# A change to a kernel

A Trainium2 kernel in raw Bass. Each change is traced through the code before it is run; then its result is given, and at the end why.

## The inputs

From the reference program:

~~~python
D_MODEL = 1024
BATCH = 1
SEQ = 256
DEPTH = 1
DEC_BATCH = 8
DEC_SEQ = 8
PAST_LEN = 2048
PAGE_SIZE = 128
HEAD_DIM = 64
MIX_WIDTH = D_MODEL
CONV_CH = MIX_WIDTH // 4
CONV_K = 31
NSA_HEADS = MIX_WIDTH // 2 // HEAD_DIM
NSA_KV_HEADS = max(1, NSA_HEADS // 4)
GQA_GROUP = NSA_HEADS // NSA_KV_HEADS
CMP_BLOCK = 64
SEL_BLOCK = 64
N_SEL = 16
WINDOW = 512
Q_BLOCK = 64
FORCE_SCORE = 1e4
RET_HEADS = MIX_WIDTH // 4 // HEAD_DIM
RET_CHUNK = 128
N_EXPERTS = 32
TOP_K = 4
D_FF = D_MODEL
SWIGLU_LIMIT = 7.0
SWIGLU_ALPHA = 1.702
MOE_BLOCK = 128
PLE_DIM = 256
DEEPNORM_ALPHA = (2 * DEPTH) ** 0.25
DEEPNORM_BETA = (8 * DEPTH) ** -0.25
LN_EPS = 1e-5
NEG_INF = -1e30
TINY = 1e-30
COL_CONV = 2 * CONV_CH
COL_Q = NSA_HEADS * HEAD_DIM
COL_KV = 6 * NSA_KV_HEADS * HEAD_DIM
COL_GATE = 3 * NSA_HEADS
COL_RET = 4 * RET_HEADS * HEAD_DIM
IN_COLS = COL_CONV + COL_Q + COL_KV + COL_GATE + COL_RET
kernel_name = 'hybrid_conv_nsa_retention_moe_decoder_step'
~~~

The reference program's inputs, by name, type and shape:

~~~text
x_prompt: float32 [1, 256, 1024]
x_sample: float32 [8, 8, 1024]
p_prompt: float32 [1, 1, 256, 256]
p_sample: float32 [1, 8, 8, 256]
cache_nsa_kv: float32 [1, 160, 128, 4, 2, 64]
cache_win_kv: float32 [1, 8, 512, 2, 2, 64]
state_ret: float32 [1, 8, 4, 64, 64]
state_conv: float32 [1, 8, 30, 256]
page_table: int32 [8, 16]
w_in: float32 [1, 1024, 2840]
w_out: float32 [1, 1024, 1024]
conv_w: float32 [1, 31, 256]
conv_b: float32 [1, 256]
conv_ln_g: float32 [1, 256]
conv_ln_b: float32 [1, 256]
ret_norm_g: float32 [1, 256]
ln1_g: float32 [1, 1024]
ln1_b: float32 [1, 1024]
w_router: float32 [1, 1024, 32]
b_router: float32 [1, 32]
w_up: float32 [1, 32, 1024, 2048]
b_up: float32 [1, 32, 2048]
w_down: float32 [1, 32, 1024, 1024]
b_down: float32 [1, 32, 1024]
w_ple: float32 [1, 256, 1024]
w_plg: float32 [1, 1024, 1024]
ln2_g: float32 [1, 1024]
ln2_b: float32 [1, 1024]
~~~

## The kernel

This version passes the check below. Parts that the changes do not touch are left out, as marked.

~~~python
import math
F = 4
D, NPR, NB, TS = 1024, 256, 8, 8
NSM = NB * TS
NT = NPR + NSM
KT = D // 128
HD, HEADS, KV, GQ = 64, 8, 2, 4
PAST, PAGE = 2048, 128
NPG = PAST // PAGE
WIN = 512
RH, CC, CK = 4, 256, 31
NE, TOPK, FF, PLE = 32, 4, 1024, 256
# ... lines 13 to 15 left out
HALF = CAP // 2
# ... lines 17 to 19 left out
MT = [128, 128, 64]
SPACED = [4 + 5 * k for k in range(6)]
TQ, TCK, TSK, TWK, TRQ, TRK, TA, TG, TCV, TSV, TWV, TGATE, TRV, TRG = 0, 4, 5, 6, 7, 9, 11, 13, 15, 16, 17, 18, 19, 21
NTILE = 23
def const_layout():
# ... lines 25 to 29 left out
    for group in (sizes, late):
        at = 0
# ... lines 32 to 39 left out
def constants():
# ... lines 41 to 54 left out
    b2, g, i, t = r // 64, r // 32 % 2, r // 8 % 4, r % 8
# ... lines 56 to 62 left out
    same = (q[None, :] // 8 == q[:, None] // 8) & (ds >= 0)
    put("dmask_s", np.stack([np.where(same, np.exp(lg[h] * np.maximum(ds, 0)), 0) for h in range(RH)], 1))
    hp = p // 64
# ... lines 66 to 93 left out
    dc = np.where(dc >= 0, dc, far)
    put("distcmp", np.stack([dc[:128], dc[128:]], 1))
    return early, retention
def jobs():
    out = [("proj", j) for j in range(NTILE)]
    out += [(w, m) for m in range(3) for w in ("rowsA", "rowsB", "rowsC", "rowsD")]
# ... lines 100 to 112 stand in the diff
            out += [("ps", (n + 1) // 4, (n + 1) % 4), ("ps", (n + 1) // 4, (n + 1) % 4 + 4)]
        if n >= 1:
            out += [("po", (n - 1) // 4, (n - 1) % 4)]
        if n < 8:
            out += [("ppt", n // 4, n % 4), ("ppt", n // 4, n % 4 + 4)]
    for c in range(3):
        out += [("att", c, 0), ("att", c, 1), ("ro", c, 0), ("ro", c, 1)]
# ... lines 120 to 128 left out
def build(nc, A, O):
# ... lines 130 to 133 left out
    ALU, ACT, AX = mybir.AluOpType, mybir.ActivationFunctionType, mybir.AxisListType.X
    MUL, ADD, SUB, MAXOP = ALU.mult, ALU.add, ALU.subtract, ALU.max
    JOB = jobs()
    LAY, NCONST, NLATE, LATE = const_layout()
    TE, VE, SE, GE = nc.tensor, nc.vector, nc.scalar, nc.gpsimd
    ctx = ExitStack()
    with ctx:
        def sem(name):
            return ctx.enter_context(nc.semaphore(name))
        def many(name, n):
            return [sem(f"{name}{k}") for k in range(n)]
        SLOT = 2048
        YCOLS = 2 * D + 3 * 128
        SIZE = 52960 - 8 * SLOT - YCOLS
        early_part = ctx.enter_context(nc.sbuf_tensor("early", [128, 8 * SLOT], f32))
        y_part = ctx.enter_context(nc.sbuf_tensor("y_part", [128, YCOLS], f32))
# ... lines 150 to 157 left out
        psum = ctx.enter_context(nc.psum_tensor("psum", [128, 8, 512], f32))
# ... lines 159 to 167 left out
            def take(self, *dims):
                a = self.of[:, self.at:self.at + math.prod(dims)]
                self.at += math.prod(dims)
                assert self.at <= self.end, (dims, self.at, self.end)
                return split(a, dims)
# ... lines 173 to 180 left out
        sel_slot = [slots01[:, 0], slots01[:, 1], slots23[:, 0], slots23[:, 1], cmp_slot[:, 0], cmp_slot[:, 1],
# ... lines 182 to 189 left out
        uT = Cut(U0, C0).take(NTILE, NT)
# ... lines 191 to 196 left out
        er = Cut(0, YCOLS, y_part)
        kvR, gateR = er.take(3, 6, 128), er.take(3, 24)
        rvR, rgR, rkR = rc.take(3, 256), rc.take(3, 256), rc.take(3, 256)
        xT = Cut(M0, X0).take(KT, NT)
        mixT = Cut(M0, X0).take(KT, NT)
# ... lines 202 to 204 left out
        win = xc.take(4, 2, 512)
        PT = xc.take(22, 128)
        assert xc.at <= X0 + 3072 + 4096
        xc.at = X0 + 3072 + 4096
        convP, convS, convY = xc.take(2, CK - 1 + NPR), xc.take(2, NB, CK - 1 + TS), xc.take(2, NT)
        vecs = xc.take(3, CC)
        cm, vcr = xc.take(NB, 2, 32), xc.take(2, 128)
        pc2 = Cut(X0, X0 + 3072 + 4096)
        Sp, PTp = pc2.take(4, 2, 256), pc2.take(4, 4, 128)
        pcT, vcp = pc2.take(16, 128), pc2.take(128)
        pcs = pc2.take(16, 4)
        v_wide = Cut(X0, X0 + 2048).take(RH, NB, 64)
        sm = xc
        cmp_p = sm.take(2, 4)
        pcm, pgc, score, score2, score3 = sm.take(32), sm.take(32), sm.take(40), sm.take(40), sm.take(40)
        selb, st = sm.take(32), sm.take(32)
        gsig, gs, gtmp = sm.take(3, 24), sm.take(4, 3), split(PT[:, 0, 0:96], (4, 24))
        mx, nmx, sums, fac = sm.take(4), sm.take(4), sm.take(4), sm.take(4)
        t8a, t8b = sm.take(8), sm.take(8)
        mxp, nmxp, sump, facp = sm.take(4, 2), sm.take(4, 2), sm.take(4, 2), sm.take(4, 2)
        mc8, sc8 = sm.take(16), sm.take(16)
# ... lines 226 to 231 stand in the diff
        retR, convR, sig = ru.take(3, 256), ru.take(3, 256), ru.take(3, 256)
        conv_t = Cut(C0 - NPR, C0).take(NPR)
        assert ru.at <= C0 - NPR and su.at <= C0 - NPR
        acc = Cut(U0, C0).take(3, D)
        h = Cut(U0 + 3 * D, C0).take(3, D)
        ln = Cut(R0, M0).take(2, D)
# ... lines 238 to 279 left out
        bank_full, bank_free = many("bank_full", 8), many("bank_free", 8)
        const_in, late_in, x_in, ids_in = sem("const_in"), sem("late_in"), sem("x_in"), sem("ids_in")
        w_in_here, cmp_here, sel_here = many("w_in_here", 4), many("cmp_here", 2), many("sel_here", NB)
        batch_means = sem("batch_means")
        conv_in, vec_in, wout_in, plg_in, ple_in = sem("conv_in"), sem("vec_in"), sem("wout_in"), sem("plg_in"), sem("ple_in")
        sin_in, xrow_in, ln1_in, ln2_in, moe_in = sem("sin_in"), sem("xrow_in"), sem("ln1_in"), sem("ln2_in"), sem("moe_in")
        vnew_in = sem("vnew_in")
        conv_e, conv_ready = sem("conv_e"), sem("conv_ready")
# ... lines 288 to 294 stand in the diff
        ret_e, ret_done, convn_in, conv_sig, mix_ready = sem("ret_e"), sem("ret_done"), sem("convn_in"), sem("conv_sig"), sem("mix_ready")
        states_ready = sem("states_ready")
        h_ready, top_ready, top_exp, sig_e = sem("h_ready"), sem("top_ready"), sem("top_exp"), sem("sig_e")
        mask_ready, G_ready, items_ready, rank_ready = sem("mask_ready"), sem("G_ready"), sem("items_ready"), sem("rank_ready")
        w_here, up_used, down_used = many("w_here", 12), sem("up_used"), sem("down_used")
        h_stored, slots_clear, entries_in, flat_ready = sem("h_stored"), sem("slots_clear"), sem("entries_in"), sem("flat_ready")
        slots_full, xg_clear, xg_here = sem("slots_full"), sem("xg_clear"), sem("xg_here")
        x_turned, x_ready = sem("x_turned"), sem("x_ready")
        hu_ready, hu_turned, turned_read, g_ready, e_ready, act_ready = sem("hu_ready"), sem("hu_turned"), sem("turned_read"), sem("g_ready"), sem("e_ready"), sem("act_ready")
        gates_ready = sem("gates_ready")
        listed_ready = sem("listed_ready")
        slots_here, low_ready, out_full, out_read = sem("slots_here"), sem("low_ready"), sem("out_full"), sem("out_read")
        wo_shifted = sem("wo_shifted")
        sum_ready, square_ready, var2_ready, std2_ready, y_mean = sem("sum_ready"), sem("square_ready"), sem("var2_ready"), sem("std2_ready"), sem("y_mean")
        y_stored, var_ready, std_ready = sem("y_stored"), sem("var_ready"), sem("std_ready")
        y_ready, y_out = sem("y_ready"), sem("y_out")
        rows_out, states_out, wincopy_out, conv_out = sem("rows_out"), sem("states_out"), sem("wincopy_out"), sem("conv_out")
        dve_step, act_step, pool_step, dve_loop, dve_tail = sem("dve_step"), sem("act_step"), sem("pool_step"), sem("dve_loop"), sem("dve_tail")
        def bank(job):
            return JOB[job] % 8
        def ps(job):
            return psum[:, bank(job), :]
        def full(eng, job):
            eng.wait_ge(bank_full[bank(job)], JOB[job] // 8 + 1)
        def freed(eng, job):
            eng.wait_ge(bank_free[bank(job)], JOB[job] // 8 + 1)
        def open_bank(pe, job):
            if JOB[job] >= 8:
                pe.wait_ge(bank_free[bank(job)], JOB[job] // 8)
        def steps(eng, s, start=0):
            n = [0]
            def seen(ins):
                n[0] += 1
                ins.then_inc(s, 1)
                eng.wait_ge(s, start + n[0])
# ... lines 330 to 347 left out
        def window_load(eng, b):
            eng.dma_start(win[:, b % 4], A["windows"][b]).then_inc(sel_here[b], 16)
        @block.sync
        def _(sp):
# ... lines 352 to 364 left out
            sp.wait_ge(batch_means, NB)
# ... lines 366 to 389 left out
            def load_up(e, k):
                src = up[e, k] if isinstance(e, int) else up[bass.ds(e, 1), k].rearrange("e p n -> (e p) n")
                sp.dma_start(chunk_in[k], src).then_inc(w_here[k], 16)
            def load_down(e, c):
                dst = chunk_in[8 + c].rearrange("p (a n) -> p a n", a=2)
                src = down[e, c] if isinstance(e, int) else down[bass.ds(e, 1), c].rearrange("e p a n -> (e p) a n")
                sp.dma_start(dst, src).then_inc(w_here[8 + c], 16)
# ... lines 397 to 449 left out
        def _(pe):
            def mm(out, lhsT, rhs, start, stop):
                return TE.matmul(out, lhsT, rhs, start=start, stop=stop, skip_group_check=True)
            def turn(out, in_):
                return TE.transpose(out, in_, ident[0:in_.shape[0], 0:in_.shape[0]])
            def close(ins, job):
                ins.then_inc(bank_full[bank(job)], 1)
            def tok(m):
                return slice(m * 128, m * 128 + MT[m])
# ... lines 459 to 484 left out
            half = [slice(b2 * 64, b2 * 64 + 64) for b2 in range(2)]
# ... lines 486 to 503 left out
            def sample_scores(p):
                for c in range(6):
                    job = ("sw", p, c)
                    open_bank(pe, job)
                    for b2 in range(2):
                        b = 2 * p + b2
                        pe.wait_ge(sel_here[b], 16 * (NPG + 1))
                        if c == 0:
                            last = mm(ps(job)[half[b2], :], Qbd[:, b], win[:, b % 4, 0], True, True)
                        elif c == 1:
                            mm(ps(job)[half[b2], 0:64], Qbd[:, b], uT[:, TWK, NPR:NT], True, True)
                            last = mm(ps(job)[half[b2], 64:128], Qbd[:, b], uT[:, TSK, NPR:NT], True, True)
                        else:
# ... lines 517 to 531 stand in the diff
            sample_values(0)
            for p in range(4):
# ... lines 534 to 540 stand in the diff
                    else:
                        turn(ps(job)[:, 0:128], S[:, 2560:2688])
# ... lines 543 to 548 stand in the diff
                open_bank(pe, ("o", p))
                freed(pe, ("vc", p))
# ... lines 551 to 575 stand in the diff
                    open_bank(pe, job)
                    gp = slice(g * 64, g * 64 + 64)
                    for i in range(4):
# ... lines 579 to 585 stand in the diff
                    job = ("pct", qi, g)
                    open_bank(pe, job)
                    for k in range(4):
                        last = turn(ps(job)[0:4, k * 128:k * 128 + 128], pcs[:, 8 * qi + 4 * g + k])
                    close(last, job)
            def prompt_turn(n):
                qi, i = n // 4, n % 4
                for g in range(2):
# ... lines 594 to 597 left out
                    for b2 in range(2):
                        for k in range(qi + 1):
                            c = (b2 * (qi + 1) + k) * 128
                            last = turn(ps(job)[:, c:c + 128], Sp[:, m % 4, b2, k * 128:k * 128 + 128])
                    close(last, job)
            def prompt_output(n):
                qi, i = n // 4, n % 4
# ... lines 605 to 618 stand in the diff
            for qi in range(2):
                for g in range(2):
                    freed(pe, ("pct", qi, g))
# ... lines 622 to 628 stand in the diff
                    prompt_turn(n)
            def head(hh):
                return slice((hh % 2) * 64, (hh % 2) * 64 + 64)
# ... lines 632 to 643 stand in the diff
                if c == 2:
# ... lines 645 to 659 stand in the diff
                    pe.wait_ge(kd_ready, c + 1)
                    for hh in range(RH):
                        last = mm(ps(job)[head(hh), (hh // 2) * 64:(hh // 2) * 64 + 64], kd[:, hh * 64:hh * 64 + 64],
                                  rvR[:, c, hh * 64:hh * 64 + 64], True, True)
                    close(last, job)
                if c == 0:
                    pe.wait_ge(pool_step, CONV_STEPS)
                job = ("cv", c)
                open_bank(pe, job)
                for k in range(2):
# ... lines 670 to 682 stand in the diff
                for hh in (2 * hp, 2 * hp + 1):
                    last = mm(ps(job)[head(hh), :], kd[0:64, hh * 64:hh * 64 + 64], v_wide[0:64, hh], True, True)
                close(last, job)
            pe.wait_ge(ple_in, 32)
            for m in range(3):
                for c in range(2):
                    job = ("ple", m, c)
                    open_bank(pe, job)
                    for k in range(2):
                        last = mm(ps(job)[0:MT[m], :], pT[:, k, tok(m)], w_ple[:, k, c * 512:c * 512 + 512], k == 0, k == 1)
                    close(last, job)
            for m in range(3):
                job = ("mx", m)
                open_bank(pe, job)
                pe.wait_ge(mix_ready, m + 1)
                for k in range(4):
                    src = (convR if k < 2 else retR)[0:MT[m], m, (k % 2) * 128:(k % 2) * 128 + 128]
                    last = turn(ps(job)[:, k * 128:k * 128 + MT[m]], src)
# ... lines 701 to 707 stand in the diff
            def mixed_out(m):
                freed(pe, ("mx", m))
                if m == 2:
                    job = ("wo", m, 0)
                    open_bank(pe, job)
                    for k in range(KT):
                        for c in range(2):
                            last = mm(ps(job)[half[c], :], mixT[:, k, tok(m)], w_out[:, k, c * 512:c * 512 + 512], k == 0, k == KT - 1)
# ... lines 716 to 783 left out
            for m in range(3):
                for c in range(2):
                    job, at = ("bd", m, c), NE * ((2 * m + c) % 3)
# ... lines 787 to 844 left out
            def item(i, begin, end):
# ... lines 846 to 869 left out
                pe.wait_ge(x_ready, i + (1 if end == NE else 2))
# ... lines 871 to 929 left out
        def _(act):
            seen = steps(act, act_step)
            def root(n, v):
                act.wait_ge(var_ready, n + 1)
                SE.activation(v, v, ACT.Sqrt).then_inc(std_ready, 1)
            def take(job, *pairs):
                full(act, job)
                for dst, src in pairs:
                    last = SE.activation(dst, src, ACT.Copy)
                last.then_inc(bank_free[bank(job)], 1)
# ... lines 940 to 948 left out
            for j in range(NTILE):
                full(act, ("proj", j))
                scale = 0.125 if j in (TQ, TQ + 1, TQ + 2, TQ + 3, TRK, TRK + 1) else 1.0
                SE.activation(uT[:, j], ps(("proj", j))[:, 0:NT], ACT.Copy, scale=scale).then_inc(bank_free[bank(("proj", j))], 1)
# ... lines 953 to 956 left out
            SE.activation(uT[:, TG:TG + 2], uT[:, TG:TG + 2], ACT.Sigmoid).then_inc(conv_e, 1)
            for m in range(3):
                M = MT[m]
                b = ps(("rowsB", m))
                take(("rowsB", m), (kvR[0:M, m, 4:6], b[0:M, 0:256].rearrange("p (a b) -> p a b", a=2)),
                     (gateR[0:M, m], b[0:M, 256:280]))
                freed(act, ("rowsB", m))
                SE.activation(gsig[0:M, m], gateR[0:M, m], ACT.Sigmoid).then_inc(gsig_ready, 1)
                take(("rowsD", m), (rkR[0:M, m], ps(("rowsD", m))[0:M, 0:256]))
            freed(act, ("rowsA", 2))
            full(act, ("rowsD", 2))
            act.wait_ge(conv_ready, 1)
            act.dma_start(Vnew[0:64], kvR[0:64, 2, 5]).then_inc(vnew_in, 16)
            act.dma_start(Vnew[64:128], kvR[0:64, 2, 3]).then_inc(vnew_in, 16)
            def exp_s(p, n):
                a, b = ((0, 576), (576, 2688))[n]
# ... lines 973 to 989 stand in the diff
                for q in (0, 2, 4):
                    take(("pt", p, q), (PT[:, 4 * q:4 * q + 4], ps(("pt", p, q)).rearrange("p (a b) -> p a b", a=4)))
            full(act, ("o", 3))
            take(("pcv",), (vcp[0:4], ps(("pcv",))[0:4, 0:128]))
            act.wait_ge(pc_max, 1)
            SE.activation(pcs, pcs, ACT.Exp).then_inc(pc_exp, 1)
            def soften(m):
                Kq = 128 * (m // 8 + 1)
                for b2 in range(2):
                    act.wait_ge(p_max, 2 * m + b2 + 1)
                    SE.activation(Sp[:, m % 4, b2, 0:Kq], Sp[:, m % 4, b2, 0:Kq], ACT.Exp, bias=nmxp[:, m % 4, b2:b2 + 1],
                                  accum_out=sump[:, m % 4, b2:b2 + 1]).then_inc(p_exp, 1)
            def scale_p(m):
                act.wait_ge(p_fac, m + 1)
                Kq = 128 * (m // 8 + 1)
# ... lines 1005 to 1021 left out
            SE.activation(sig[:, 0:2], rgR[:, 0:2], ACT.Sigmoid).then_inc(ret_e, 1)
            SE.activation(sig[0:64, 2], rgR[0:64, 2], ACT.Sigmoid).then_inc(ret_e, 1)
# ... lines 1024 to 1027 left out
            for m in range(3):
# ... lines 1029 to 1031 left out
                SE.activation(sig[0:M, m], convR[0:M, m], ACT.Sigmoid).then_inc(conv_sig, 1)
# ... lines 1033 to 1047 left out
            SE.activation(sg[0:64, 0:512], ps(("wo", 2, 0))[64:128], ACT.Copy).then_inc(wo_shifted, 1)
# ... lines 1049 to 1053 left out
            for m in range(3):
                M = MT[m]
                act.wait_ge(top_ready, m + 1)
                SE.activation(g4[0:M, m], top8[0:M, m, 0:4], ACT.Exp, bias=neg_top[0:M, m:m + 1], accum_out=gsum[0:M, m:m + 1]).then_inc(top_exp, 1)
            def squash_gate(m):
                M = MT[m]
                for c in range(2):
# ... lines 1061 to 1064 left out
                    SE.activation(sg[0:M, 0:512], ps(job)[0:M], ACT.Sigmoid).then_inc(bank_free[bank(job)], 1)
            def rows_copy(i):
                act.wait_ge(x_turned, i + 1)
                SE.activation(x_sb.rearrange("p (a k) n -> p a (k n)", a=2), psum[:, 6:8, :], ACT.Copy).then_inc(x_ready, 1)
            def last_squash():
# ... lines 1070 to 1073 left out
                SE.activation(sg[0:64, 512:D], ps(job)[64:128], ACT.Sigmoid).then_inc(bank_free[bank(job)], 1)
# ... lines 1075 to 1081 left out
            def hidden_copy(i, many_slots):
                with act.If(many_slots > 0):
                    act.wait_ge(up_used, i * 8 + 8)
                    SE.activation(hidden.rearrange("p g (b n) -> p (g b) n", b=2), psum[:, 0:4, :], ACT.Copy).then_inc(hu_ready, 1)
                with act.If(many_slots < 1):
                    act.wait_ge(up_used, i * 8 + 8)
                    SE.activation(hidden[:, 0].rearrange("p (b n) -> p b n", b=2), psum[:, 0:2, :], ACT.Copy).then_inc(hu_ready, 1)
# ... lines 1089 to 1098 left out
            def squash(i, many_slots):
                with act.If(many_slots > 0):
                    act.wait_ge(g_ready, i + 1)
                    SE.activation(act_sb, gg, ACT.Sigmoid, scale=SALPHA).then_inc(e_ready, 1)
                with act.If(many_slots < 1):
                    act.wait_ge(g_ready, i + 1)
                    SE.activation(act_sb[:, :, 0:HALF], gg[:, :, 0:HALF], ACT.Sigmoid, scale=SALPHA).then_inc(e_ready, 1)
# ... lines 1106 to 1127 left out
            def statistics():
                for m in range(3):
# ... lines 1130 to 1132 left out
                    SE.activation(spare, acc[0:M, m], ACT.Copy, scale=-1.0 / D, accum_out=mean).then_inc(y_mean, 1)
                    act.wait_ge(y_mean, m + 1)
                    SE.activation(spare, acc[0:M, m], ACT.Square, bias=mean, accum_out=y_sq[0:M, m:m + 1]).then_inc(square_ready, 1)
                    act.wait_ge(var2_ready, m + 1)
                    SE.activation(y_std[0:M, m:m + 1], y_sq[0:M, m:m + 1], ACT.Sqrt).then_inc(std2_ready, 1)
# ... lines 1138 to 1148 left out
        def _(dve):
            seen = steps(dve, dve_step)
            def take(job, *pairs):
                full(dve, job)
                for dst, src in pairs:
                    last = VE.tensor_copy(dst, src)
                last.then_inc(bank_free[bank(job)], 1)
                freed(dve, job)
# ... lines 1157 to 1188 left out
            for k in range(2):
                last = VE.tensor_tensor(convS[:, k, :, CK - 1:], uT[:, TA + k, NPR:NT].rearrange("p (b t) -> p b t", t=TS),
                                        uT[:, TG + k, NPR:NT].rearrange("p (b t) -> p b t", t=TS), MUL)
            last.then_inc(conv_ready, 1)
            for m in range(3):
                M = MT[m]
                a, c = ps(("rowsA", m)), ps(("rowsC", m))
                take(("rowsA", m), (kvR[0:M, m, 0:4], a[0:M].rearrange("p (a b) -> p a b", a=4)))
                take(("rowsC", m), (rvR[0:M, m], c[0:M, 0:256]), (rgR[0:M, m], c[0:M, 256:512]))
            for kind, t in enumerate((TCK, TCV)):
                seen(VE.tensor_reduce(cmp_p[:, kind], uT[:, t, 0:NPR].rearrange("p (n s) -> p n s", s=64), AX, ADD))
            VE.tensor_scalar(cmp_p, cmp_p, 1.0 / 64, None, MUL).then_inc(pmean_ready, 1)
            full(dve, ("rowsD", 2))
            seen(VE.memset(Qbd, 0.0))
            for g in range(2):
                gp = slice(g * 64, g * 64 + 64)
                last = VE.tensor_copy(Qbd[gp, :, g * 32:g * 32 + 32].rearrange("p b (i t) -> p b i t", t=TS),
                                      uT[gp, TQ:TQ + 4, NPR:NT].rearrange("p i (b t) -> p b i t", t=TS))
                if g == 0:
                    seen(last)
            last.then_inc(qbd_ready, 1)
            full(dve, ("gates",))
            VE.tensor_tensor(gtmp, ps(("gates",))[:, 0:96].rearrange("p (a b) -> p a b", a=4),
                             const("headmask").unsqueeze(1).to_broadcast([128, 4, 24]), MUL).then_inc(bank_free[bank(("gates",))], 1)
# ... lines 1213 to 1216 left out
            def add_bias(p):
                if p:
                    full(dve, ("pt", p - 1, 5))
                for c in range(6):
# ... lines 1221 to 1226 left out
                    else:
                        at = 640 + 512 * (c - 2)
                        last = VE.scalar_tensor_tensor(out=S[:, at:at + 512], in0=ps(job), scalar=const("chunkbase")[:, c - 2:c - 1],
                                                       in1=const("tabsel"), op0=ADD, op1=ADD)
                    last.then_inc(bank_free[bank(job)], 1)
                    if c == 1:
                        freed(dve, job)
                        seen(VE.tensor_reduce(mx[:, 1:2], S[:, 0:576], AX, MAXOP))
                        VE.tensor_scalar(nmx[:, 1:2], mx[:, 1:2], -1.0, None, MUL).then_inc(s_max, 1)
                freed(dve, ("sw", p, 5))
            def compressed(p):
                job = ("sc", p)
                full(dve, job)
                VE.tensor_tensor(st, ps(job)[:, 0:32], const("tabcmp"), ADD).then_inc(bank_free[bank(job)], 1)
                freed(dve, job)
                seen(VE.tensor_reduce(mx[:, 0:1], st, AX, MAXOP))
                VE.tensor_scalar(nmx[:, 0:1], mx[:, 0:1], -1e29, -1.0, MAXOP, MUL).then_inc(cmp_max, 1)
# ... lines 1244 to 1247 left out
                VE.tensor_scalar(pcm, st, fac[:, 0:1], None, MUL).then_inc(pcm_ready, 1)
                dve.wait_ge(pcm_ready, p + 1)
                VE.tensor_scalar(pgc, pcm, gs[:, p, 0:1], None, MUL).then_inc(pgc_ready, 1)
            def select(p):
                job = ("imp", p)
                full(dve, job)
                VE.tensor_copy(score[:, 1:31], ps(job)[:, 1:31]).then_inc(bank_free[bank(job)], 1)
                freed(dve, job)
                seen(VE.max(t8a, score))
                seen(VE.match_replace(score2, t8a, score, -2.0))
                seen(VE.max(t8b, score2))
                seen(VE.match_replace(score3, t8b, score2, -2.0))
# ... lines 1260 to 1300 stand in the diff
                job = ("ps", qi, hh)
                full(dve, job)
                dist = const("distp")[:, 0:128] if qi == 0 else const("distp")[:, 128:384]
                if n >= 4:
                    m = n - 4
                    full(dve, ("ppt", m // 8, (m % 8) // 2 + 4 * (m % 2)))
                VE.scalar_tensor_tensor(out=Sp[:, n % 4, :, 0:Kq], in0=dist.unsqueeze(1).to_broadcast([128, 2, Kq]),
                                        scalar=NSLOPE[hh], in1=ps(job).rearrange("p (a b) -> p a b", a=2)[:, :, 0:Kq],
                                        op0=MUL, op1=ADD).then_inc(bank_free[bank(job)], 1)
                freed(dve, job)
                seen(VE.tensor_reduce(mxp[:, n % 4], Sp[:, n % 4, :, 0:Kq], AX, MAXOP))
                VE.tensor_scalar(nmxp[:, n % 4], mxp[:, n % 4], -1.0, None, MUL).then_inc(p_max, 2)
            def prompt_factor(n):
                qi, hh = n // 8, (n % 8) // 2 + 4 * (n % 2)
# ... lines 1315 to 1318 left out
                VE.tensor_tensor(f, f, gsig[:, qi, 3 * hh + 1:3 * hh + 3], MUL).then_inc(p_fac, 1)
            dve.wait_ge(late_in, 16)
            for qi in range(2):
                for g in range(2):
# ... lines 1323 to 1327 left out
                    last.then_inc(bank_free[bank(job)], 1)
# ... lines 1329 to 1331 left out
            VE.tensor_tensor(pcs, pcs, mc8.unsqueeze(2).to_broadcast([128, 16, 4]), SUB).then_inc(pc_max, 1)
# ... lines 1333 to 1340 left out
            VE.tensor_tensor(pcs, pcs, sc8.unsqueeze(2).to_broadcast([128, 16, 4]), MUL).then_inc(pc_ready, 1)
# ... lines 1342 to 1363 left out
            def weigh(c, decay):
                M = MT[c]
                for z in range(2):
                    job = ("att", c, z)
                    full(dve, job)
                    VE.tensor_tensor(attT[0:M, z::2, 0:M], ps(job)[0:M].rearrange("p (h e) -> p h e", h=RH)[:, z::2, 0:M],
                                     decay[0:M, z::2], MUL).then_inc(bank_free[bank(job)], 1)
# ... lines 1371 to 1382 left out
            for c in range(2):
# ... lines 1384 to 1387 left out
                if c:
                    full(dve, ("ro", 0, 1))
                    VE.tensor_tensor(q_dec, uT[:, TRQ:TRQ + 2, 128:256], const("qdec", 2, 128), MUL).then_inc(qd_ready, 1)
# ... lines 1391 to 1395 left out
                else:
# ... lines 1397 to 1400 left out
                    last.then_inc(bank_free[bank(job)], 1)
# ... lines 1402 to 1415 left out
            for z in range(2):
# ... lines 1417 to 1419 left out
                VE.tensor_tensor(o, o, heads(ps(job)[0:64, 0:256])[:, z::2], ADD).then_inc(bank_free[bank(job)], 1)
                freed(dve, job)
            dve.wait_ge(sin_in, 16)
            for hp in range(2):
                job = ("rS_s", hp)
                full(dve, job)
                VE.scalar_tensor_tensor(out=s_in[:, hp], in0=s_in[:, hp], scalar=const("cdec_s")[:, hp:hp + 1],
                                        in1=ps(job).rearrange("p (b e) -> p b e", b=NB), op0=MUL, op1=ADD)\
                    .then_inc(bank_free[bank(job)], 1)
# ... lines 1429 to 1464 left out
            for m in range(3):
                M = MT[m]
                a, t = acc[0:M, m], h[0:M, m]
                for c in range(2):
# ... lines 1469 to 1479 left out
                    last.then_inc(bank_free[bank(job)], 1)
# ... lines 1481 to 1493 left out
            def choose(m):
                M, job = MT[m], ("router", m)
                full(dve, job)
                VE.tensor_tensor(lg[0:M], ps(job)[0:M, 0:NE], br[0:M, 0], ADD).then_inc(bank_free[bank(job)], 1)
# ... lines 1498 to 1504 left out
                VE.tensor_reduce(Mk[0:M, m], onehot[0:M, m].rearrange("p k e -> p e k"), AX, ADD).then_inc(mask_ready, 1)
            round_step = float(NE - CAP * NI)
            def place(m):
                M, job = MT[m], ("rank", m)
                full(dve, job)
                VE.tensor_tensor(weighted[0:M, m], onehot[0:M, m], ps(job)[0:M, 0:NE].unsqueeze(1).to_broadcast([M, TOPK, NE]), MUL)\
                    .then_inc(bank_free[bank(job)], 1)
                freed(dve, job)
                at = rank[0:M, m]
# ... lines 1514 to 1526 left out
            def gated_embedding(m):
                M = MT[m]
                for c in range(2):
                    cols = slice(c * 512, c * 512 + 512)
                    freed(dve, ("plg", m, c))
                    freed(dve, ("ple", m, c))
                    VE.tensor_tensor(acc[0:M, m, cols], sg[0:M, 0:512], ple[m][0:M, cols], MUL).then_inc(sig_e, 1)
# ... lines 1534 to 1549 left out
            VE.tensor_reduce(r1[:, 3:4], ps(job)[:, 0:NE], AX, MAXOP).then_inc(bank_free[bank(job)], 1)
# ... lines 1551 to 1561 left out
            VE.tensor_copy(G[:, :, 1:3], G[:, :, 0:1].to_broadcast([128, 3, 2, NE])).then_inc(G_ready, 1)
# ... lines 1563 to 1570 left out
            def list_round(n, spare):
                turn = slice(n * NE, (n + 1) * NE)
# ... lines 1573 to 1589 left out
            VE.memset(r1[:, 6:7], 0.0).then_inc(bank_free[bank(("GT",))], 1)
# ... lines 1591 to 1596 left out
            def add_bias_rows(m):
                M = MT[m]
                for c in range(2):
# ... lines 1600 to 1602 left out
                    if m < 2:
                        VE.tensor_tensor(a, a, ps(job)[0:M], ADD).then_inc(bank_free[bank(job)], 1)
                    else:
                        VE.scalar_tensor_tensor(out=a, in0=h[0:M, m, c * 512:c * 512 + 512], scalar=ALPHA, in1=ps(job)[0:M],
                                                op0=MUL, op1=ADD).then_inc(bank_free[bank(job)], 1)
# ... lines 1608 to 1625 left out
            def hidden_rows(i, e, many_slots):
                bias = bup[:, bass.ds(e, 1)].rearrange("p a (s j) -> p (a s) j", s=2)
                turned = psum[:, 6:8, :].rearrange("p a (j n) -> p (a j) n", n=128)
                def take_group(g, count):
                    cols = slice(g * HALF, (g + 1) * HALF)
# ... lines 1631 to 1634 left out
                def rows(n):
# ... lines 1636 to 1638 left out
                    VE.tensor_scalar(u, u, LIMIT, -LIMIT, ALU.min, MAXOP).then_inc(dve_loop, 4)
# ... lines 1640 to 1652 left out
            def low_rows(i, e, many_slots, first):
                def group(g):
                    return VE.tensor_tensor(to_token[:, g], token_iota, slot_token[:, g, bass.ds(i, 1)].to_broadcast([128, NT]), ALU.is_equal)
                def begin():
# ... lines 1657 to 1730 left out
        def _(pool):
# ... lines 1732 to 1763 left out
            for b in range(NB):
                rows = kvR[b * TS:(b + 1) * TS, 2, 4:6].rearrange("p a b -> p (a b)")
# ... lines 1766 to 1812 left out
def lay_out(x):
# ... lines 1814 to 1816 left out
    rows = np.concatenate([a["x_prompt"].reshape(NPR, D), a["x_sample"].reshape(NSM, D)])
    pr = np.concatenate([a["p_prompt"].reshape(NPR, PLE), a["p_sample"].reshape(NSM, PLE)])
    w = a["w_in"][0]
    at = {}
    o = 0
    for name, n in (("a", 256), ("g", 256), ("q", 512), ("kv", 768), ("gate", 24), ("rq", 256), ("rk", 256), ("rv", 256), ("rg", 256)):
        at[name] = w[:, o:o + n]
# ... lines 1824 to 1826 left out
    cols = [q[:, :, i].reshape(D, 128) for i in range(4)] + [kv[:, 0], kv[:, 2], kv[:, 4]]
    cols += [at["rq"], at["rk"], at["a"], at["g"], kv[:, 1], kv[:, 3], kv[:, 5], at["gate"], np.zeros((D, 104), w.dtype), at["rv"], at["rg"]]
    cols = np.concatenate(cols, 1)
# ... lines 1830 to 1838 left out
    att = wo[256:768].reshape(KV, GQ, HD, D).transpose(1, 0, 2, 3).reshape(512, D)
# ... lines 1840 to 1886 left out
~~~

## The check

Each version is built for the chip and then run in the instruction-level simulator with its race detector on. The run must end, and the outputs must be finite and agree with the reference within bounds. A version can fail by a data race, a semaphore race, a deadlock, NaN or inf, wrong values, a read of memory that it has not written, or a refusal by the build. The simulator fills memory that was never written with NaN and refuses most reads of bytes that still belong to an earlier tile.

## Change 1, to the kernel above

~~~diff
--- before.py
+++ after.py
@@ -100,13 +100,13 @@
     out += [("gates",)]
     out += [("sw", 0, c) for c in range(6)] + [("sc", 0), ("imp", 0), ("vc", 0)]
     for p in range(4):
-        out += [("pt", p, q) for q in range(6)]
+        out += [("pt", p, 0)] + ([("oT", p - 1)] if p else []) + [("pt", p, q) for q in range(1, 6)]
         if p < 3:
             out += [("sw", p + 1, c) for c in range(6)] + [("sc", p + 1)]
         out += [("o", p)]
         if p < 3:
             out += [("imp", p + 1), ("vc", p + 1)]
-    out += [("pcv",)] + [("pc", qi, g) for qi in range(2) for g in range(2)]
+    out += [("oT", 3), ("pcv",)] + [("pc", qi, g) for qi in range(2) for g in range(2)]
     out += [("ps", 0, 0), ("ps", 0, 4)] + [("pct", qi, g) for qi in range(2) for g in range(2)]
     for n in range(9):
         if n < 7:
@@ -226,6 +226,7 @@
         stats, mv, rstd = er.take(4, 6), er.take(4, 2), er.take(4)
         su = Cut(U0 + 11 * NT, C0)
         S, Qbd, Vnew = su.take(2688), su.take(NB, 64), su.take(128)
+        o_rows, fac_pair = su.take(128), su.take(4, 2)
         ru = Cut(U0 + 11 * NT, C0)
         attT, q_dec, kd = ru.take(RH, 128), ru.take(2, 128), ru.take(256)
         S1, S2 = ru.take(2, 64), ru.take(2, 64)
@@ -288,7 +289,7 @@
         gsig_ready, qbd_ready = sem("gsig_ready"), sem("qbd_ready")
         means_ready, cmp_max, cmp_exp, pcm_ready = sem("means_ready"), sem("cmp_max"), sem("cmp_exp"), sem("pcm_ready")
         pgc_ready = sem("pgc_ready")
-        s_max, s_exp, s_fac, s_scaled = sem("s_max"), sem("s_exp"), sem("s_fac"), sem("s_scaled")
+        s_max, s_exp = sem("s_max"), sem("s_exp")
         pmean_ready, pc_max, pc_exp, pc_ready = sem("pmean_ready"), sem("pc_max"), sem("pc_exp"), sem("pc_ready")
         p_max, p_exp, p_fac, p_scaled = sem("p_max"), sem("p_exp"), sem("p_fac"), sem("p_scaled")
         kd_ready, qd_ready, rets_ready = sem("kd_ready"), sem("qd_ready"), sem("rets_ready")
@@ -517,15 +518,26 @@
                             q = 4 * (c - 2)
                             last = mm(ps(job)[half[b2], :], Qbd[:, b], sel_slot[b][:, q:q + 4, 0], True, True)
                     close(last, job)
-            def sample_output(p, b2):
-                job, cols, b = ("o", p), half[b2], 2 * p + b2
-                out = ps(job)[:, cols]
-                mm(out, vcr[0:32, b2], PT[0:32, 21, cols], True, False)
-                for t in range(21):
-                    v = (win[:, b % 4, 1, t * 128:t * 128 + 128] if t < 4 else
-                         Vnew if t == 4 else sel_slot[b][:, t - 5, 1])
-                    last = mm(out, v, PT[:, t, cols], False, t == 20)
+            def sample_output(p, values, at):
+                for n, (v, rows, t) in enumerate(values):
+                    for b2 in range(2):
+                        mm(ps(("o", p))[half[b2], at * 128:at * 128 + 128], PT[rows, t, half[b2]], v(b2), n == 0, n == len(values) - 1)
+            def part_of_output(p, values, begin, end):
+                for n in range(begin, end):
+                    v, rows, t = values[n]
+                    for b2 in range(2):
+                        last = mm(ps(("o", p))[half[b2], 128:256], PT[rows, t, half[b2]], v(b2), n == 0, n == len(values) - 1)
                 return last
+            def window_values(p):
+                old = [(lambda b2, t=t: win[:, (2 * p + b2) % 4, 1, t * 128:t * 128 + 128], slice(0, 128), t) for t in range(4)]
+                return old + [(lambda b2: Vnew[0:64], slice(0, 64), 4)]
+            def chosen_values(p):
+                old = [(lambda b2, t=t: sel_slot[2 * p + b2][:, t - 5, 1], slice(0, 128), t) for t in range(5, 21)]
+                return [(lambda b2: Vnew[64:128], slice(64, 128), 4)] + old
+            def turn_output(p):
+                freed(pe, ("o", p))
+                open_bank(pe, ("oT", p))
+                close(turn(ps(("oT", p))[:, 0:128], o_rows), ("oT", p))
             sample_scores(0)
             sample_cmp(0)
             sample_importance(0)
@@ -534,7 +546,7 @@
                 for q in range(6):
                     job = ("pt", p, q)
                     open_bank(pe, job)
-                    pe.wait_ge(s_scaled, 2 * p + (1 if q == 0 else 2))
+                    pe.wait_ge(s_exp, 2 * p + (1 if q == 0 else 2))
                     if q < 5:
                         for k in range(4):
                             last = turn(ps(job)[:, k * 128:k * 128 + 128], S[:, (4 * q + k) * 128:(4 * q + k) * 128 + 128])
@@ -543,6 +555,8 @@
                         pe.wait_ge(pgc_ready, p + 1)
                         last = turn(ps(job)[0:32, 128:256], pgc)
                     close(last, job)
+                    if p and q == 0:
+                        turn_output(p - 1)
                 if p < 3:
                     sample_scores(p + 1)
                     sample_cmp(p + 1)
@@ -551,25 +565,33 @@
                 pe.wait_ge(vnew_in, 32)
                 for q in range(6):
                     freed(pe, ("pt", p, q))
-                sample_output(p, 0)
+                sample_output(p, window_values(p), 0)
+                sample_output(p, [(lambda b2: vcr[0:32, b2], slice(0, 32), 21)], 2)
+                chosen = chosen_values(p)
                 if p < 3:
+                    part_of_output(p, chosen, 0, 8)
                     sample_importance(p + 1)
-                close(sample_output(p, 1), ("o", p))
-                if p < 3:
+                    close(part_of_output(p, chosen, 8, 17), ("o", p))
                     sample_values(p + 1)
+                else:
+                    close(part_of_output(p, chosen, 0, 17), ("o", p))
+            turn_output(3)
             job = ("pcv",)
             open_bank(pe, job)
             pe.wait_ge(pmean_ready, 1)
             close(turn(ps(job)[0:4, 0:128], cmp_p[:, 1]), job)
-            def prompt_scores(qi, hh):
-                i, g = hh % 4, hh // 4
-                gp = slice(g * 64, g * 64 + 64)
+            def prompt_scores(qi, i):
                 Kq = 128 * (qi + 1)
-                job = ("ps", qi, hh)
-                open_bank(pe, job)
-                q = uT[gp, TQ + i, qi * 128:qi * 128 + 128]
-                mm(ps(job)[:, 0:Kq], q, uT[gp, TSK, 0:Kq], True, True)
-                close(mm(ps(job)[:, 256:256 + Kq], q, uT[gp, TWK, 0:Kq], True, True), job)
+                tokens = slice(qi * 128, qi * 128 + 128)
+                pair = [("ps", qi, i), ("ps", qi, i + 4)]
+                for job in pair:
+                    open_bank(pe, job)
+                for b2, t in enumerate((TSK, TWK)):
+                    for g in range(2):
+                        gp = slice(g * 64, g * 64 + 64)
+                        last = mm(ps(pair[g])[:, 256 * b2:256 * b2 + Kq], uT[gp, TQ + i, tokens], uT[gp, t, 0:Kq], True, True)
+                        if b2:
+                            close(last, pair[g])
             for qi in range(2):
                 for g in range(2):
                     job = ("pc", qi, g)
@@ -579,7 +601,6 @@
                         last = mm(ps(job)[:, 4 * i:4 * i + 4], uT[gp, TQ + i, qi * 128:qi * 128 + 128], cmp_p[gp, 0], True, True)
                     close(last, job)
             prompt_scores(0, 0)
-            prompt_scores(0, 4)
             pe.wait_ge(pc_ready, 1)
             for qi in range(2):
                 for g in range(2):
@@ -605,14 +626,14 @@
                 job = ("po", qi, i)
                 open_bank(pe, job)
                 for g in range(2):
-                    m = 2 * n + g
-                    gp = slice(g * 64, g * 64 + 64)
                     freed(pe, ("ppt", qi, i + 4 * g))
-                    out = ps(job)[gp, 0:128]
-                    mm(out, vcp[0:4, gp], pcT[0:4, 8 * qi + i + 4 * g], True, False)
-                    for b2 in range(2):
-                        for k in range(qi + 1):
-                            last = mm(out, kvR[:, k, 3 + 2 * b2, gp], PTp[:, m % 4, b2 * (qi + 1) + k], False,
+                out = [ps(job)[g * 64:g * 64 + 64, 0:128] for g in range(2)]
+                for g in range(2):
+                    mm(out[g], vcp[0:4, g * 64:g * 64 + 64], pcT[0:4, 8 * qi + i + 4 * g], True, False)
+                for b2 in range(2):
+                    for k in range(qi + 1):
+                        for g in range(2):
+                            last = mm(out[g], kvR[:, k, 3 + 2 * b2, g * 64:g * 64 + 64], PTp[:, (2 * n + g) % 4, b2 * (qi + 1) + k], False,
                                       b2 == 1 and k == qi)
                 close(last, job)
             freed(pe, ("pcv",))
@@ -622,7 +643,6 @@
             for n in range(9):
                 if n < 7:
                     prompt_scores((n + 1) // 4, (n + 1) % 4)
-                    prompt_scores((n + 1) // 4, (n + 1) % 4 + 4)
                 if n >= 1:
                     prompt_output(n - 1)
                 if n < 8:
@@ -632,12 +652,13 @@
             for c in range(3):
                 M = MT[c]
                 for z in range(2):
-                    job = ("att", c, z)
-                    open_bank(pe, job)
-                    for hh in (z, z + 2):
-                        last = mm(ps(job)[0:M, hh * 128:hh * 128 + M], uT[head(hh), TRK + hh // 2, tok(c)],
-                                  uT[head(hh), TRQ + hh // 2, tok(c)], True, True)
-                    close(last, job)
+                    open_bank(pe, ("att", c, z))
+                for hh in range(RH):
+                    job = ("att", c, hh % 2)
+                    last = mm(ps(job)[0:M, hh * 128:hh * 128 + M], uT[head(hh), TRK + hh // 2, tok(c)],
+                              uT[head(hh), TRQ + hh // 2, tok(c)], True, True)
+                    if hh >= 2:
+                        close(last, job)
                 if c == 1:
                     freed(pe, ("rS", 0))
                     pe.wait_ge(qd_ready, 1)
@@ -645,15 +666,20 @@
                     pe.wait_ge(rets_ready, 1)
                     pe.wait_ge(sin_in, 16)
                 for z in range(2):
-                    job = ("ro", c, z)
-                    open_bank(pe, job)
+                    open_bank(pe, ("ro", c, z))
                     freed(pe, ("att", c, z))
-                    for hh in (z, z + 2):
-                        out = ps(job)[0:M, hh * 64:hh * 64 + 64]
-                        last = mm(out, attT[0:M, hh, 0:M], rvR[0:M, c, hh * 64:hh * 64 + 64], True, c != 1)
-                        if c == 1:
-                            last = mm(out, q_dec[head(hh), hh // 2], S1[head(hh), hh // 2], False, True)
-                    close(last, job)
+                for hp in range(2):
+                    for z in range(2):
+                        hh = 2 * hp + z
+                        last = mm(ps(("ro", c, z))[0:M, hh * 64:hh * 64 + 64], attT[0:M, hh, 0:M], rvR[0:M, c, hh * 64:hh * 64 + 64], True, c != 1)
+                        if hp and c != 1:
+                            close(last, ("ro", c, z))
+                    if c == 1:
+                        for z in range(2):
+                            hh = 2 * hp + z
+                            last = mm(ps(("ro", c, z))[0:M, hh * 64:hh * 64 + 64], q_dec[head(hh), hh // 2], S1[head(hh), hh // 2], False, True)
+                            if hp:
+                                close(last, ("ro", c, z))
                 if c < 2:
                     job = ("rS", c)
                     open_bank(pe, job)
@@ -670,13 +696,15 @@
                     last = turn(ps(job)[0:MT[c], k * 128:k * 128 + 128], convY[:, k, tok(c)])
                 close(last, job)
             for z in range(2):
-                job = ("ri", z)
-                open_bank(pe, job)
-                for hh in (z, z + 2):
-                    for b in range(NB):
+                open_bank(pe, ("ri", z))
+            for hp in range(2):
+                for b in range(NB):
+                    for z in range(2):
+                        job, hh = ("ri", z), 2 * hp + z
                         last = mm(ps(job)[0:64, hh * 64:hh * 64 + 64], q_wide[head(hh), hh // 2, b],
                                   s_in[head(hh), hh // 2, b], b == 0, b == NB - 1)
-                close(last, job)
+                        if hp and b == NB - 1:
+                            close(last, job)
             for hp in range(2):
                 job = ("rS_s", hp)
                 open_bank(pe, job)
@@ -701,7 +729,7 @@
                 close(last, job)
             pe.wait_ge(wout_in, 16)
             for p in range(4):
-                freed(pe, ("o", p))
+                freed(pe, ("oT", p))
             for qi in range(2):
                 for i in range(4):
                     freed(pe, ("po", qi, i))
@@ -973,17 +1001,11 @@
                 act.wait_ge(s_max, 2 * p + n + 1)
                 SE.activation(S[:, a:b], S[:, a:b], ACT.Exp, bias=nmx[:, n + 1:n + 2],
                               accum_out=sums[:, n + 1:n + 2]).then_inc(s_exp, 1)
-            def scale_s(p, n):
-                a, b = ((0, 576), (576, 2688))[n]
-                act.wait_ge(s_fac, 2 * p + n + 1)
-                SE.activation(S[:, a:b], S[:, a:b], ACT.Copy, scale=fac[:, n + 1:n + 2]).then_inc(s_scaled, 1)
             for p in range(4):
                 exp_s(p, 0)
                 act.wait_ge(cmp_max, p + 1)
                 SE.activation(st, st, ACT.Exp, bias=nmx[:, 0:1], accum_out=sums[:, 0:1]).then_inc(cmp_exp, 1)
-                scale_s(p, 0)
                 exp_s(p, 1)
-                scale_s(p, 1)
                 if p:
                     full(act, ("o", p - 1))
                 take(("vc", p), (vcr[0:32], ps(("vc", p))[0:32, 0:256].rearrange("p (a b) -> p a b", a=2)))
@@ -1260,41 +1282,50 @@
                 seen(VE.tensor_scalar(selb, score3[:, 0:32], -2.0, -NEG, ALU.is_equal, MUL))
                 seen(VE.tensor_scalar(selb, selb, -NEG, None, SUB))
                 blocks = S[:, 640:2688].rearrange("p (n s) -> p n s", s=64)
-                seen(VE.tensor_tensor(blocks, blocks, selb.unsqueeze(2).to_broadcast([128, 32, 64]), ADD))
-                seen(VE.tensor_reduce(mx[:, 2:3], S[:, 576:2688], AX, MAXOP))
-                VE.tensor_scalar(nmx[:, 2:3], mx[:, 2:3], -1.0, None, MUL).then_inc(s_max, 1)
+                seen(VE.tensor_reduce(mx[:, 2:3], S[:, 576:640], AX, MAXOP))
+                seen(VE.tensor_tensor_reduce(blocks, blocks, selb.unsqueeze(2).to_broadcast([128, 32, 64]), 1.0, mx[:, 2:3], ADD, MAXOP, mx[:, 3:4]))
+                VE.tensor_scalar(nmx[:, 2:3], mx[:, 3:4], -1.0, None, MUL).then_inc(s_max, 1)
             def factor(p, n):
                 dve.wait_ge(s_exp, 2 * p + n + 1)
-                f = fac[:, n + 1:n + 2]
+                f = fac_pair[:, p, n:n + 1]
                 seen(VE.tensor_scalar(f, sums[:, n + 1:n + 2], TINY, None, MAXOP))
                 seen(VE.reciprocal(f, f))
-                VE.tensor_scalar(f, f, gs[:, p, 2 - n:3 - n], None, MUL).then_inc(s_fac, 1)
+                seen(VE.tensor_scalar(f, f, gs[:, p, 2 - n:3 - n], None, MUL))
+            def combine_output(p):
+                job = ("o", p)
+                full(dve, job)
+                seen(VE.tensor_scalar(o_rows, ps(job)[:, 0:128], fac_pair[:, p, 0:1], None, MUL))
+                seen(VE.scalar_tensor_tensor(out=o_rows, in0=ps(job)[:, 128:256], scalar=fac_pair[:, p, 1:2], in1=o_rows, op0=MUL, op1=ADD))
+                VE.tensor_tensor(o_rows, ps(job)[:, 256:384], o_rows, ADD).then_inc(bank_free[bank(job)], 1)
+            def take_output(p):
+                src = ps(("oT", p))[:, 0:128].rearrange("p (b g i t) -> p b g i t", b=2, g=2, i=4)
+                cols = slice(NPR + 16 * p, NPR + 16 * p + 16)
+                full(dve, ("oT", p))
+                for g in range(2):
+                    gp = slice(g * 64, g * 64 + 64)
+                    last = VE.tensor_copy(mixT[gp, 2:6, cols].rearrange("p i (b t) -> p i b t", b=2),
+                                          src[gp, :, g].rearrange("p b i t -> p i b t"))
+                last.then_inc(bank_free[bank(("oT", p))], 1)
             add_bias(0)
             compressed(0)
             select(0)
             cache_means(6)
             for p in range(4):
-                factor(p, 1)
                 if p == 0:
                     cache_means(7)
                 if p:
-                    full(dve, ("o", p - 1))
+                    take_output(p - 1)
                 for q in (1, 3):
                     take(("pt", p, q), (PT[:, 4 * q:4 * q + 4], ps(("pt", p, q)).rearrange("p (a b) -> p a b", a=4)))
                 b = ps(("pt", p, 5))
                 take(("pt", p, 5), (PT[:, 20], b[:, 0:128]), (PT[0:32, 21], b[0:32, 128:256]))
+                factor(p, 1)
                 if p < 3:
                     add_bias(p + 1)
                     compressed(p + 1)
                     select(p + 1)
-                src = ps(("o", p))[:, 0:128].rearrange("p (b g i t) -> p b g i t", b=2, g=2, i=4)
-                cols = slice(NPR + 16 * p, NPR + 16 * p + 16)
-                full(dve, ("o", p))
-                for g in range(2):
-                    gp = slice(g * 64, g * 64 + 64)
-                    last = VE.tensor_copy(mixT[gp, 2:6, cols].rearrange("p i (b t) -> p i b t", b=2),
-                                          src[gp, :, g].rearrange("p b i t -> p i b t"))
-                last.then_inc(bank_free[bank(("o", p))], 1)
+                combine_output(p)
+            take_output(3)
             def prompt_scores(n):
                 qi, hh = n // 8, (n % 8) // 2 + 4 * (n % 2)
                 Kq = 128 * (qi + 1)
~~~

### Trace

1. Hunks in order.
- `jobs()`: adds `("oT", p)`, four jobs, so later banks move by four.
- Buffers: `o_rows` (128) and `fac_pair` (8) are added behind `Vnew`.
- Semaphores: `s_fac` and `s_scaled` go.
- PE sample output: `PT` becomes stationary and values moving. There are three column regions of bank `("o", p)`, and `turn_output` follows.
- PE `pt` waits on `s_exp`. `turn_output(p - 1)` comes after q=0.
- PE prompt scores, `po`, `att`, `ro`, `ri`: matmuls interleaved, banks opened in pairs except in `po`.
- PE final wait is on `("oT", p)`.
- ACT: `scale_s` removed.
- DVE: fused add and max, `factor` into `fac_pair`, `combine_output`, `take_output`.

2. Job order and banks. PE runs pt(p,0), oT(p-1), pt(p,1..5), sw(p+1,·), sc, o(p), imp(p+1), vc(p+1), which is the list's order. For p=1, oT(0) has the job eight earlier at sw(1,3), freed by `add_bias(1)`. pt(1,4) has o(0), freed by `combine_output(0)`. sw(2,2) has oT(0), freed by `take_output(0)`. o(1) has pt(1,5), freed by a DVE take. imp(2) has sw(2,0). None of these frees comes later than what its wait needs.

3. Can the new chain deadlock? Trip p=0: no oT. DVE takes pt, runs `factor(0,1)`, `add_bias(1)`, `compressed(1)`, `select(1)`, `combine_output(0)`. `select(1)` needs imp(1), which PE issues inside o(0) before its close. Then PE closes o(0), does vc(1), then pt(1,0), which waits `s_exp` 3. ACT's third increment needs `s_max` 3 from `add_bias(1)`, already given. `turn_output(0)` waits for o(0) to be freed by `combine_output(0)`, and `take_output(0)` follows on DVE. Last trip: `turn_output(3)` needs `combine_output(3)`, which needs only the close of o(3). No cycle.

4. `s_exp` values. ACT increments it twice per p. q=0 reads `S[:, 0:512]`, inside the first range 0:576, at 2p+1. q=1 reads 512:1024 and waits 2p+2. No printed `s_fac` or `s_scaled` use survives. The call `factor(p, 0)` is not printed. The old ACT order (`scale_s(p, 0)` before `exp_s(p, 1)`) required it before `select` finished, so it stands in left-out lines, and the new `fac_pair[:, p, 0:1]` is written by it.

5. Overwrites. `add_bias(p+1)` waits pt(p,5) full before rewriting `S`. `sums[:, 2:3]` is rewritten by `exp_s(p+1, 1)`, which waits on `s_max` from `select(p+1)`, later than `factor(p, 1)` on DVE. `nmx[:, 2:3]` is likewise rewritten after DVE has waited on `s_exp`. `PT` takes on DVE at p follow `full` of o(p-1) in `combine_output(p-1)`; ACT's follow its own `full(act, ("o", p - 1))`. Closed.

6. `o_rows`. Its three writes are separated by `seen`, and the last carries the `bank_free` increment that `turn_output` waits for. The next write, in `combine_output(p)`, comes after DVE's `full(dve, ("oT", p - 1))`. So PE has finished reading.

7. Placement. `su` starts at U0+3520; old content is 2688+512+128=3328, so `o_rows` is U0+6848..6976 and `fac_pair` ends at 6984. `uT` needs 23·320=7360 words, so C0-NPR is at least U0+7104: the assertion holds. The range lies in `uT` tile 21 (6720..7040), which `Vnew` already overlays. The first `fac_pair` write follows DVE's `full(dve, ("rowsD", 2))`, after the row turns. If nothing lies between `S2` and `retR`, `ru` puts `sig[0:64, 2]` on the same bytes. ACT writes it after its `p_max` waits; DVE gives those after `take_output(3)`, which waited oT(3). Ordered.

8. Output arithmetic. `lhsT` is `PT[rows, t, half[b2]]` [K,64] and `rhs` [K,128], so 64 query rows land on the partitions of `half[b2]`. Tile 4 holds columns 512..639: rows 0:64 window-new against `Vnew[0:64]` (kvR 5), rows 64:128 selected-new against `Vnew[64:128]` (kvR 3). Lists are 5, 1 and 17 long; `part_of_output` covers 0..8 and 8..17. The factors are per query: n=0 scales region 0, n=1 region 1, and region 2 already carries `gs` through `pgc`. After the turn, `src[gp, :, g]` picks channel and query of one g. Correct.

9. Written bits. The Trainium skill's PSUM page says a first matmul clears bits over the whole bank in the quadrants it writes. In o(p), for each b2, region 0 finishes before region 2 starts, and region 2 before region 1. b2=0 and b2=1 use different quadrants. In `po` the two g groups are in different quadrants. In `ro` with c=1, bank z gets its hp=0 start, then its `q_dec` add, then the hp=1 start. In `ri`, each hp finishes b=0..7 before the next. Closed.

10. Row tiles. The PSUM page warns that TensorE writes from different row tiles must not meet in one bank and quadrant. Prompt scores, `att` and `ri` keep row half z or g to its own bank. In o(p), though, `Vnew[0:64]` matmuls are followed by two `vcr[0:32]` matmuls, then `Vnew[64:128]` into the same bank and quadrants 0-1, with no wait. Is this a collision? The measured collision is between row tiles of one tiling mode. Here the two 64-row matmuls into each half are separated by 32-row ones, and the skill does not say how a change of mode overlaps. The addresses differ (columns 0:128, 256:384, 128:256), so no value is shared. This stays open as a real risk on the chip and a possible report of the check.

11. Paired opening. ps(qi,i) and ps(qi,i+4), and att/ro z=0,1, are adjacent jobs; no printed free of the second depends on the first being closed. ro z waits for att z to be freed, after both att closes. `attT` readers of bank z precede that bank's close, so a DVE wait on it still covers them.

12. DVE fusion. `mx[:, 2:3]` holds the max over 576:640 and seeds the reduction over the 2048 biased scores; `mx[:, 3:4]` exists in `take(4)`. `seen` orders both. Argument order and support of `tensor_tensor_reduce` rest on the builder, whose lines are not shown. Unnormalised exponentials are at most 1, so scaling afterwards is safe.

13. Later fixed banks (`psum[:, 6:8]`, `psum[:, 0:4]`) against the four-job shift: the deciding waits are left out.

14. Weighing. No printed wait, count or overwrite fails. The riskiest new access is `o_rows`, closed by `full(dve, ("oT", p - 1))` and `freed(pe, ("o", p))`. The row-tile sequence in o(p) is the likeliest fault and would be a bank conflict; the fused reduce comes next. The forecast is a pass, with moderate confidence.

Verdict before the run: it passes the check (chance of passing: 63 in 100).

### Result

The version failed with a data race.

~~~text
PsumBankConflict: PSUM bank conflict (core 0): PE WRITE(psum) and the earlier PE WRITE(psum) both use PSUM bank 2, partitions 0-31, and nothing orders them: the earlier instruction is PE instruction #293 and engine PE is only synchronized with PE instructions through #268. PSUM collision: two Tensor Engine matmuls from different row tiles (stationary operands at SBUF partitions 0 and 64, tiling mode 64x64) write the same PSUM bank quadrant (partitions 0-63 and 0-63) without ordering. The PE array runs different row tiles of one tiling mode concurrently; on trn2 this is NRT error 1004 (PSUM_COLLISION) at 4 or more fp32 columns per matmul and silently wrong sums at 1-2 columns.
Prior Instruction I-2166 :  PE Matmult out=[dt.float32@psum_set+1024:[[4096, 64], [1, 128]]] in=[dt.float32@arena_set+14912:[[34144, 64], [1, 128]], dt.float32@arena_set+27792:[[34144, 64], [1, 64]]] start_tensor_calc=False stop_tensor_calc=True tile_size=(64, 64) tile_position=(0, 0) 
Current Instruction I-2170 :  PE Matmult out=[dt.float32@psum_set+1152:[[4096, 64], [1, 128]]] in=[dt.float32@arena_set+2200128:[[34144, 64], [1, 128]], dt.float32@arena_set+2213008:[[34144, 64], [1, 64]]] start_tensor_calc=True stop_tensor_calc=False tile_size=(64, 64) tile_position=(64, 0) 
~~~

## Trying a fix

Step 10 found it: the `Vnew[0:64]` write (I-2166, row 0) and the `Vnew[64:128]` write (I-2170, row 64) share mode 64x64, bank 2, partitions 0-63. PE is synchronized only through #268, the earlier write is #293. PE must wait for completion between them.

~~~diff
--- before.py
+++ after.py
@@ -290,5 +290,5 @@
         means_ready, cmp_max, cmp_exp, pcm_ready = sem("means_ready"), sem("cmp_max"), sem("cmp_exp"), sem("pcm_ready")
         pgc_ready = sem("pgc_ready")
-        s_max, s_exp = sem("s_max"), sem("s_exp")
+        s_max, s_exp, low_rows_done = sem("s_max"), sem("s_exp"), sem("low_rows_done")
         pmean_ready, pc_max, pc_exp, pc_ready = sem("pmean_ready"), sem("pc_max"), sem("pc_exp"), sem("pc_ready")
         p_max, p_exp, p_fac, p_scaled = sem("p_max"), sem("p_exp"), sem("p_fac"), sem("p_scaled")
@@ -522,5 +522,6 @@
                 for n, (v, rows, t) in enumerate(values):
                     for b2 in range(2):
-                        mm(ps(("o", p))[half[b2], at * 128:at * 128 + 128], PT[rows, t, half[b2]], v(b2), n == 0, n == len(values) - 1)
+                        last = mm(ps(("o", p))[half[b2], at * 128:at * 128 + 128], PT[rows, t, half[b2]], v(b2), n == 0, n == len(values) - 1)
+                return last
             def part_of_output(p, values, begin, end):
                 for n in range(begin, end):
@@ -567,5 +568,6 @@
                     freed(pe, ("pt", p, q))
                 sample_output(p, window_values(p), 0)
-                sample_output(p, [(lambda b2: vcr[0:32, b2], slice(0, 32), 21)], 2)
+                sample_output(p, [(lambda b2: vcr[0:32, b2], slice(0, 32), 21)], 2).then_inc(low_rows_done, 1)
+                pe.wait_ge(low_rows_done, p + 1)
                 chosen = chosen_values(p)
                 if p < 3:
~~~

The increment sits on the last `vcr[0:32]` matmul, after both `Vnew[0:64]` writes, and matmuls complete in order, so `p + 1` covers them. The wait needs only earlier PE work and cannot deadlock. One semaphore is added where the change removed two. What remains is a hidden fault later, in `combine_output`, the fused reduce's values or left-out bank users; a pass is likelier than not. Chance of passing: 79 in 100.

The patched version passed the check.

The run confirms the self-wait: with it the check finds no fault in this version, which was not run on a chip. It cures the fault. "PE must wait for completion between them" is too narrow: separate banks or full-height operands would also remove the hazard. Given up is the overlap, in each trip `p`, of the chosen-value matmuls with the window and `vcr` matmuls before them. The printed code shows no other place to mend.

## Why change 1 failed

The rule that decides the case is in the Trainium skill's PSUM page: TensorE writes from different row tiles of one tiling mode may not meet in one bank and quadrant unordered, and software must supply the order. Before the change `Vnew` was one 128-row operand, so these lines had no second row tile.

Whether a chip is harmed stays open: the skill records error 1004 at four or more columns, and these matmuls write 128. Whether the 32-row matmuls in between would separate the pair there was not run.

The trace in hindsight. Step 10 reached the exact pair but left it open. It supposed that 32-row matmuls between the two 64-row ones might separate them, and added "The addresses differ". The skill guards PSUM by bank and quadrant, not by address. The printed calls had no wait between `slice(0, 64)` and `slice(64, 128)`, for every `p`, and that was enough to forecast a data race. Step 14 called this the likeliest fault, yet forecast a pass.

Step 4 also overreached: the old ACT order does not require `factor(p, 0)` before `select` finished. It requires only that it precede `factor(p, 1)`, since `exp_s(p, 1)` stood behind `scale_s(p, 0)`. Step 12's doubt about the fused reduce closes as far as the check goes: the patched version keeps it.

To carry over. When matmuls of one tiling mode take their operands from different row tiles, as a full-height matmul split at partition 64 does, check whether both write one PSUM bank and quadrant with nothing that makes the later wait for the earlier to complete. Different columns do not supply that order, and the check did not accept the 32-row matmuls in between as supplying it.
